# A change to a kernel

A Trainium2 kernel in Tile. Each change is traced through the code before it is run; then its result is given, and at the end why.

## The reference

~~~python
import jax, jax.numpy as jnp
from jax import lax
import numpy as np
D_MODEL = 1024
BATCH = 1
SEQ = 1024
DEPTH = 1
N_SB_HEADS = 8
SB_HEAD_DIM = 64
SB_WIDTH = N_SB_HEADS * SB_HEAD_DIM
POOL_WINDOWS = (2, 4, 8, 16)
N_POOL_GROUPS = len(POOL_WINDOWS)
POOL_GROUP_DIM = 128
POOL_WIDTH = N_POOL_GROUPS * POOL_GROUP_DIM
MIX_WIDTH = SB_WIDTH + POOL_WIDTH
IN_PROJ_WIDTH = 3 * SB_WIDTH + POOL_WIDTH
Q_BLOCK = 128
N_EXPERT_GROUPS = 4
EXPERTS_PER_GROUP = 4
N_EXPERTS = N_EXPERT_GROUPS * EXPERTS_PER_GROUP
TOP_K_IN_GROUP = 2
EXPERT_HIDDEN = 512
DEEPNORM_ALPHA = (2.0 * DEPTH) ** 0.25
DEEPNORM_BETA = (8.0 * DEPTH) ** -0.25
LN_EPS = 1e-5
N_MOD = 6
kernel_name = "hybrid_stickbreak_pool_hmoe_deepnorm_adaln"
def layer_norm(x, gain=None, bias=None):
    xf = x.astype(jnp.float32)
    mu = jnp.mean(xf, axis=-1, keepdims=True)
    var = jnp.mean(jnp.square(xf - mu), axis=-1, keepdims=True)
    y = (xf - mu) * lax.rsqrt(var + LN_EPS)
    if gain is not None:
        y = y * gain.astype(jnp.float32) + bias.astype(jnp.float32)
    return y.astype(x.dtype)
def stick_breaking_attention(q, k, v):
    seq = q.shape[2]
    scale = SB_HEAD_DIM ** -0.5
    outs = []
    for blk in range(seq // Q_BLOCK):
        start = blk * Q_BLOCK
        end = start + Q_BLOCK
        qb = q[:, :, start:end]
        kb = k[:, :, :end]
        vb = v[:, :, :end]
        z = jnp.einsum('bhqd,bhkd->bhqk', qb, kb).astype(jnp.float32) * scale
        q_pos = start + jnp.arange(Q_BLOCK)[:, None]
        k_pos = jnp.arange(end)[None, :]
        causal = k_pos < q_pos
        log_beta = jnp.where(causal, jax.nn.log_sigmoid(z), -jnp.inf)
        log_not_beta = jnp.where(causal, jax.nn.log_sigmoid(-z), 0.0)
        after = lax.cumsum(log_not_beta, axis=3, reverse=True) - log_not_beta
        att = jnp.exp(log_beta + after)
        outs.append(jnp.einsum('bhqk,bhkd->bhqd', att.astype(vb.dtype), vb))
    return jnp.concatenate(outs, axis=2)
def causal_pool_minus_self(xg, window):
    seq = xg.shape[1]
    xf = xg.astype(jnp.float32)
    cs = jnp.cumsum(xf, axis=1)
    lag = jnp.pad(cs, ((0, 0), (window, 0), (0, 0)))[:, :seq]
    count = jnp.minimum(jnp.arange(seq) + 1, window).astype(jnp.float32)
    mean = (cs - lag) / count[None, :, None]
    return (mean - xf).astype(xg.dtype)
def multiscale_pool(p, w_pool, pool_scale):
    b, s, _ = p.shape
    groups = [causal_pool_minus_self(p[..., g * POOL_GROUP_DIM:(g + 1) * POOL_GROUP_DIM], w)
              for g, w in enumerate(POOL_WINDOWS)]
    pooled = jnp.stack(groups, axis=2)
    mixed = jnp.einsum('bsgc,gce->bsge', pooled, w_pool).reshape(b, s, POOL_WIDTH)
    return mixed * pool_scale
def hierarchical_moe(u, w_rg, b_rg, w_re, b_re, w_gate, w_up, w_down):
    t, d = u.shape
    g_logits = (u @ w_rg).astype(jnp.float32) + b_rg.astype(jnp.float32)
    g_prob = jax.nn.softmax(g_logits, axis=-1)
    g_p, g_idx = lax.top_k(g_prob, 1)
    e_logits = ((u @ w_re).astype(jnp.float32) + b_re.astype(jnp.float32)).reshape(
        t, N_EXPERT_GROUPS, EXPERTS_PER_GROUP)
    e_sel = jnp.take_along_axis(e_logits, g_idx[:, :, None], axis=1)[:, 0]
    e_top, e_idx = lax.top_k(e_sel, TOP_K_IN_GROUP)
    e_w = jax.nn.softmax(e_top, axis=-1) * g_p
    expert_id = g_idx * EXPERTS_PER_GROUP + e_idx
    combine = jnp.sum(jax.nn.one_hot(expert_id, N_EXPERTS, dtype=jnp.float32) * e_w[..., None],
                      axis=1)
    y = jnp.zeros((t, d), jnp.float32)
    for e in range(N_EXPERTS):
        h = jax.nn.silu(u @ w_gate[e]) * (u @ w_up[e])
        y = y + combine[:, e:e + 1] * (h @ w_down[e]).astype(jnp.float32)
    return y.astype(u.dtype)
def setup_inputs(seed: int = 0) -> dict:
    key = jax.random.key(seed)
    ks = jax.random.split(key, 20)
    f32 = jnp.float32
    n = lambda k, shape, s: jax.random.normal(k, shape, f32) * s
    d = D_MODEL
    w_in = n(ks[4], (DEPTH, d, IN_PROJ_WIDTH), d ** -0.5)
    v_cols = jnp.zeros((IN_PROJ_WIDTH,), f32).at[2 * SB_WIDTH:3 * SB_WIDTH].set(1.0)
    w_in = w_in * (1.0 + (DEEPNORM_BETA - 1.0) * v_cols)
    return {
        "x": n(ks[0], (BATCH, SEQ, d), 1.0),
        "c": n(ks[1], (BATCH, d), 1.0),
        "w_ada": n(ks[2], (DEPTH, d, N_MOD * d), 0.1 * d ** -0.5),
        "b_ada": n(ks[3], (DEPTH, N_MOD * d), 0.01),
        "w_in": w_in,
        "w_pool": n(ks[5], (DEPTH, N_POOL_GROUPS, POOL_GROUP_DIM, POOL_GROUP_DIM), POOL_GROUP_DIM ** -0.5),
        "pool_scale": 1.0 + n(ks[6], (DEPTH, POOL_WIDTH), 0.05),
        "w_out": n(ks[7], (DEPTH, MIX_WIDTH, d), DEEPNORM_BETA * MIX_WIDTH ** -0.5),
        "ln1_g": 1.0 + n(ks[8], (DEPTH, d), 0.02),
        "ln1_b": n(ks[9], (DEPTH, d), 0.02),
        "w_router_group": n(ks[10], (DEPTH, d, N_EXPERT_GROUPS), d ** -0.5),
        "b_router_group": n(ks[11], (DEPTH, N_EXPERT_GROUPS), 0.01),
        "w_router_expert": n(ks[12], (DEPTH, d, N_EXPERTS), d ** -0.5),
        "b_router_expert": n(ks[13], (DEPTH, N_EXPERTS), 0.01),
        "w_gate": n(ks[14], (DEPTH, N_EXPERTS, d, EXPERT_HIDDEN), d ** -0.5),
        "w_up": n(ks[15], (DEPTH, N_EXPERTS, d, EXPERT_HIDDEN), DEEPNORM_BETA * d ** -0.5),
        "w_down": n(ks[16], (DEPTH, N_EXPERTS, EXPERT_HIDDEN, d), DEEPNORM_BETA * EXPERT_HIDDEN ** -0.5),
        "ln2_g": 1.0 + n(ks[17], (DEPTH, d), 0.02),
        "ln2_b": n(ks[18], (DEPTH, d), 0.02),
    }
def reference(x, c, w_ada, b_ada, w_in, w_pool, pool_scale, w_out, ln1_g, ln1_b,
              w_router_group, b_router_group, w_router_expert, b_router_expert,
              w_gate, w_up, w_down, ln2_g, ln2_b):
    b, s, d = x.shape
    heads = lambda t: t.reshape(b, s, N_SB_HEADS, SB_HEAD_DIM).transpose(0, 2, 1, 3)
    for layer in range(DEPTH):
        mod = jax.nn.silu(c) @ w_ada[layer] + b_ada[layer]
        shift1, scale1, gate1, shift2, scale2, gate2 = [m[:, None, :] for m in jnp.split(mod, N_MOD, axis=-1)]
        u = layer_norm(x) * (1.0 + scale1) + shift1
        proj = u @ w_in[layer]
        q, k, v, p = jnp.split(proj, [SB_WIDTH, 2 * SB_WIDTH, 3 * SB_WIDTH], axis=-1)
        o_sb = stick_breaking_attention(heads(q), heads(k), heads(v))
        o_sb = o_sb.transpose(0, 2, 1, 3).reshape(b, s, SB_WIDTH)
        o_pool = multiscale_pool(p, w_pool[layer], pool_scale[layer])
        mixed = jnp.concatenate([o_sb, o_pool], axis=-1) @ w_out[layer]
        x = layer_norm(DEEPNORM_ALPHA * x + (1.0 + gate1) * mixed, ln1_g[layer], ln1_b[layer])
        u = layer_norm(x) * (1.0 + scale2) + shift2
        y = hierarchical_moe(u.reshape(b * s, d), w_router_group[layer], b_router_group[layer],
                             w_router_expert[layer], b_router_expert[layer],
                             w_gate[layer], w_up[layer], w_down[layer]).reshape(b, s, d)
        x = layer_norm(DEEPNORM_ALPHA * x + (1.0 + gate2) * y, ln2_g[layer], ln2_b[layer])
    return x
_drawn_inputs = setup_inputs
def setup_inputs(seed=0):
    import zlib
    import numpy as np
    out = dict(_drawn_inputs(seed))
    spreads = {}
    factors = {'b_ada': 6.167,
     'pool_scale': 3.402,
     'ln1_g': 24.574,
     'ln1_b': 23.372,
     'b_router_group': 200.0,
     'b_router_expert': 200.0,
     'ln2_g': 23.757,
     'ln2_b': 23.998,
     'w_router_expert': 19.226,
     'w_router_group': 6.523,
     'w_gate': 5.814,
     'w_up': 5.431,
     'w_down': 5.434}
    for name, (base, spread) in spreads.items():
        noise = np.random.default_rng([zlib.crc32(name.encode()), seed]).standard_normal(out[name].shape)
        drawn = base * np.exp(spread * noise) if base else spread * noise
        out[name] = __import__('jax').numpy.asarray(drawn.astype(out[name].dtype))
    for name, factor in factors.items():
        out[name] = (out[name] * factor).astype(out[name].dtype)
    return out
~~~

## The kernel

This version passes the check below. Parts that the changes do not touch are left out, as marked.

~~~python
from contextlib import ExitStack
import numpy as np
import concourse.bass as bass
import concourse.tile as tile
from concourse import mybir
from concourse._compat import with_exitstack
F32 = mybir.dt.float32
F32R = mybir.dt.float32r
BF16 = mybir.dt.bfloat16
I32 = mybir.dt.int32
AF = mybir.ActivationFunctionType
OP = mybir.AluOpType
PSUM = bass.MemoryType.PSUM
DRAM = bass.MemoryType.DRAM
P = 128
S = 1024
D = 1024
NT = S // P
KC = D // P
HD = 64
HB = 64
PICK = (mybir.EngineType.Pool, lambda nc: nc.gpsimd)
HALF = (slice(0, HD), slice(HD, P))
TG = 2
NPAIR = 4
# ... lines 26 to 34 left out
L2 = 1
L4 = 2
NB = 2
PY = 1
PT = 0.0
NFILL = 47
NSB = NFILL - 2
# ... lines 42 to 47 left out
PRE = 0
# ... lines 49 to 55 left out
LS = 800
BS1 = 14
BR1 = 2
BS2 = 16
BR2 = 2
BATCH = ((1, 0), (3, 2), (5, 4), (6, 6), (7, 7))
ADA = (0, 2, 4, 6, 8, 11, 14, 17, 20)
# ... lines 63 to 74 stand in the diff
FL = 2
UP = tuple(range(8))
DN = tuple(range(7, -1, -1))
ORDERS = (UP, UP, DN, DN)
WINDOWS = (2, 4, 8, 16)
def row_bcast(ap, n, off=0):
    return bass.AP(tensor=ap.tensor, offset=ap.offset + off, ap=[[0, P], [1, n]])
@with_exitstack
def hybrid_layer(ctx: ExitStack, tc: tile.TileContext, x, c, w_ada, b_ada, w_qk, w_v, w_p, w_pool,
                 pool_scale, w_out, ln1_g, ln1_b, w_r, b_r, w_moe, ln2_g, ln2_b, eye, out):
    nc = tc.nc
    consts = ctx.enter_context(tc.tile_pool(name="consts", bufs=1))
    dram = ctx.enter_context(tc.tile_pool(name="dram", bufs=1, space=DRAM))
    pss = ExitStack()
    ps = pss.enter_context(tc.tile_pool(name="ps", bufs=2, space=PSUM))
    ybuf = dram.tile([S, D], F32, name="ybuf")
    u2d = dram.tile([S, D], F32, name="u2d")
# ... lines 92 to 96 left out
    ident = consts.tile([P, P], F32, name="ident")
    nc.sync.dma_start(ident, eye)
    tri = consts.tile([P, P], BF16, name="tri")
    nc.vector.tensor_scalar(tri, diff, 0.0, None, op0=OP.is_gt)
    mlim = consts.tile([P, P], F32, name="mlim")
    nc.vector.tensor_scalar(mlim, tri, -0.5, 3.0e38, op0=OP.add, op1=OP.mult)
    zcol = consts.tile([P, 1], F32, name="zcol")
    nc.gpsimd.memset(zcol, 0.0)
# ... lines 105 to 117 left out
    def after(a, b, c=mybir.DependencyClass.NoSync):
        tc.add_manual_dep(b.ins, a.ins.name, mybir.DependencyInfo(c, mybir.DependencyReason.DATA), reason="order")
    def layer_norm_stats(src, st):
# ... lines 121 to 126 left out
        nc.vector.tensor_scalar(rs, mv[:, 1:2], EPS, None, op0=OP.add)
        nc.gpsimd.tensor_tensor(rs, rs, nhalf, op=OP.pow)
        return mv[:, 0:1], rs
    low, attn, ph = ExitStack(), ExitStack(), ExitStack()
    hold = ctx.enter_context(tc.tile_pool(name="hold", bufs=1))
    arena = hold.tile([P, 4, D], F32, name="arena")
    mixT = hold.tile([P, KC, S], F32, name="mixT")
    if True:
        up = ph.enter_context(tc.tile_pool(name="up", side="right", bufs=1))
        uh = up.tile([P, KC, S], F32R, name="uh")
        ul = up.tile([P, KC, S], F32R, name="ul")
        wi = ph.enter_context(tc.tile_pool(name="wi", side="right", bufs=2))
        sgl = [None]
        def load_w(src, raw=None, m="av"):
            raw_first = raw is not None
            if raw is None:
# ... lines 143 to 145 left out
            if m[0] == "a":
                ih = nc.scalar.activation(h, raw, AF.Copy)
                if raw_first and SGA:
                    after(sgl[0], ih)
            elif m[0] == "v":
                nc.vector.tensor_copy(h, raw)
            else:
                nc.gpsimd.tensor_copy(h, raw)
            l = wi.tile([P, KC, P], F32R, name="wl")
            (nc.vector if m[1] == "v" else nc.gpsimd).tensor_sub(l, raw, h)
# ... lines 156 to 167 stand in the diff
            Q[cpair] = qk.tile([P, S], F32, name="q")
# ... lines 169 to 176 stand in the diff
                                           accum_out=mod[:, d:d + 1])
        with ExitStack() as p1:
            wvp = p1.enter_context(tc.tile_pool(name="wvp", side="right", bufs=1))
            wvl = wvp.tile([P, KC, 512], F32R, name="wvl")
            wvh = wvp.tile([P, KC, 512], F32R, name="wvh")
            def v_mm(pv, i, k):
                ts = slice(i * P, (i + 1) * P)
                nc.tensor.matmul(pv, uh[:, k, ts], wvh[:, k], start=k == 0, stop=False)
                nc.tensor.matmul(pv, uh[:, k, ts], wvl[:, k], start=False, stop=False)
                nc.tensor.matmul(pv, ul[:, k, ts], wvh[:, k], start=False, stop=k == KC - 1)
            def half_mm(k, n, zqk, pv):
                cs = slice(n * 512, (n + 1) * 512)
# ... lines 189 to 194 left out
            def modulate(k, n):
                cs = slice(n * 512, (n + 1) * 512)
                s1, h1 = mod[:, 8 + k:9 + k], mod[:, k:k + 1]
                nc.scalar.activation(uh[:, k, cs], xT[:, k, cs], AF.Identity, bias=h1, scale=s1)
                nc.vector.tensor_scalar(xT[:, k, cs], xT[:, k, cs], s1, h1, op0=OP.mult, op1=OP.add)
                (nc.vector if (k, n) in ULV else nc.gpsimd).tensor_sub(ul[:, k, cs], xT[:, k, cs], uh[:, k, cs])
            def accumulators():
                zqk, zv = ps.tile([P, 1024], F32, name="zz"), ps.tile([P, 1024], F32, name="zz")
                return zqk, [ps.tile([P, 512], F32, name="mm") for _ in range(2)] + [zv[:, :512], zv[:, 512:]]
            xT = mixT
            with ExitStack() as p0:
                adap = p0.enter_context(tc.tile_pool(name="adap", bufs=AB))
                st = p0.enter_context(tc.tile_pool(name="st", bufs=3))
# ... lines 208 to 210 left out
                nc.scalar.activation(sc, cc, AF.Sigmoid)
                nc.vector.tensor_mul(sc, sc, cc)
                cb = adap.tile([P, KC, P], F32, name="wada")
                nc.vector.tensor_copy(cb, sc[:, :, None].to_broadcast([P, KC, P]))
                pz = ps.tile([P, 1024], F32, name="zz")
                for k in range(KC):
                    nc.tensor.matmul(pz[:, k * P:(k + 1) * P], cb[:, k], ident, start=True, stop=True)
                if SGD:
                    nc.vector.tensor_copy(sg, pz)
                else:
                    sgl[0] = nc.scalar.activation(sg, pz, AF.Copy)
                def x_tile(i):
                    xt = arena[:, i] if i < 4 else adap.tile([P, D], F32, name="wada")
                    nc.sync.dma_start(xt, x[i * P:(i + 1) * P])
                    mean, rs = layer_norm_stats(xt, st)
                    nb = st.tile([P, 1], F32, name="nb")
                    if XN[i] != "a":
                        nc.vector.tensor_scalar(nb, mean, -1.0, None, op0=OP.mult)
                        eng = nc.gpsimd if XN[i] == "p" else nc.vector
                        eng.tensor_scalar(xt, xt, nb, rs, op0=OP.add, op1=OP.mult)
                    else:
                        nc.vector.tensor_scalar(nb, mean, rs, -1.0, op0=OP.mult, op1=OP.mult)
                        nc.scalar.activation(xt, xt, AF.Identity, bias=nb, scale=rs)
                    for g in range(2):
                        pt = ps.tile([P, 4, P], F32, name="tr")
                        for j in range(4):
                            nc.tensor.transpose(pt[:, j], xt[:, (4 * g + j) * P:(4 * g + j + 1) * P], ident)
                        dst = xT[:, 4 * g:4 * g + 4, i * P:(i + 1) * P]
                        if (i, g) in XD:
                            nc.vector.tensor_copy(dst, pt)
                        else:
                            ev = nc.scalar.activation(dst, pt, AF.Copy)
# ... lines 243 to 255 left out
                for k in range(KC):
# ... lines 257 to 260 left out
                    ada(8 + k, arena[:, k % 4] if k >= 4 else adap.tile([P, D], F32, name="wada"))
                    ada(k, adap.tile([P, D], F32, name="wada"))
# ... lines 263 to 267 left out
                    nc.scalar.activation(wvh[:, k], wvr, AF.Copy)
                    nc.gpsimd.tensor_sub(wvl[:, k], wvr, wvh[:, k])
                    nc.vector.tensor_scalar(mod[:, 8 + k:9 + k], mod[:, 8 + k:9 + k], 1.0, None, op0=OP.add)
# ... lines 271 to 274 left out
            V = ctx.enter_context(tc.tile_pool(name="vp", bufs=1)).tile([P, NPAIR, NT, P], F32, name="V")
            qk0 = low.enter_context(tc.tile_pool(name="qk0", bufs=1))
            qe, ke = new_q(0), new_k(0)
            def evacuate(n, zqk, pv):
                cs = slice(n * 512, (n + 1) * 512)
                qe(zqk[:, :512], cs)
                ke(zqk[:, 512:], cs)
                for i in range(4):
                    nc.scalar.activation(V[:, :, 4 * n + i], pv[i].rearrange("p (c t) -> p c t", c=NPAIR), AF.Copy)
# ... lines 284 to 286 left out
            zqk, pv = accumulators()
            for k in range(KC):
                modulate(k, 1)
                half_mm(k, 1, zqk, pv)
                for d in range(16 + ADA[k], 16 + ADA[k + 1]):
                    ada(d, arena[:, d % 4])
            evacuate(1, zqk, pv)
# ... lines 294 to 384 stand in the diff
            pT = pp.tile([P, S], F32, name="pT")
            wpl = pp.tile([P, P], F32, name="wpl")
            nc.sync.dma_start(wpl, w_pool[:, g])
            yield from proj_steps(wf, lambda p, cs: nc.scalar.activation(pT[:, cs], p, AF.Copy))
            side.append(pool_tail(g, pT, wpl))
        def pool_tail(g, pT, wpl):
            w = WINDOWS[g]
            cur, step = pT, 1
            sa = mixT[:, 4 + g]
            nc.gpsimd.tensor_copy(sa[:, S - 1:], pT[:, S - 1:])
            while step < w:
                n2 = S - step
                for a in range(0, n2, 344):
                    b = min(a + 344, n2)
                    nc.gpsimd.tensor_add(sa[:, a:b], cur[:, a:b], cur[:, a + step:b + step])
                cur = sa
                step *= 2
                yield
            for a in range(0, S, 512):
                cs = slice(a, a + 512)
                b = min(a + 512, S - w)
                nc.gpsimd.tensor_scalar(sa[:, a:b], sa[:, a:b], 1.0 / w, None, op0=OP.mult)
                if b < a + 512:
                    nc.gpsimd.tensor_mul(sa[:, b:S], sa[:, b:S], rcnt[:, 16 - w:])
# ... lines 409 to 411 left out
            for n in range(2):
                cs = slice(n * 512, (n + 1) * 512)
                pm = ps.tile([P, 512], F32, name="mm")
                nc.tensor.matmul(pm, wpl, sa[:, cs], start=True, stop=True)
                nc.scalar.activation(mixT[:, 4 + g, cs], pm, AF.Copy, scale=pscale[:, g:g + 1])
        side = []
        def proj_steps(wf, evac):
            h, l = wf
            for n in range(2):
                cs = slice(n * 512, (n + 1) * 512)
                po = ps.tile([P, 512], F32, name="mm")
# ... lines 423 to 429 left out
        def fillers():
            seq = FILL
            wn = w_first
            for n, f in enumerate(seq):
                wf = wn
                if n + 1 < len(seq):
                    wn = load_f(seq[n + 1])
                if isinstance(f, int):
                    yield from pool_group(f, wf)
# ... lines 439 to 480 stand in the diff
            nc.vector.tensor_scalar(mod[:, a:a + 8], mod[:, a:a + 8], 1.0, None, op0=OP.add)
        nc.vector.tensor_scalar(mod[:, 40:48], mod[:, 40:48], 1.0, None, op0=OP.add)
        pt = ps.tile([P, 512], F32, name="tr")
        nc.tensor.transpose(pt[:32, :P], mod[:, 16:48], ident)
        rowsb = consts.tile([P, P], F32, name="rowsb")
        nc.scalar.activation(rowsb[:32], pt[:32, :P], AF.Copy)
        nc.sync.dma_start(modrow[:], rowsb[:32])
        pps.close()
        ph.close()
    vrow = [V[:, r].rearrange("p n t -> p (n t)") for r in range(NPAIR)]
# ... lines 491 to 493 left out
    p3 = p3s.enter_context(tc.tile_pool(name="p3", side="right", bufs=1))
    wos = ExitStack()
    wo = wos.enter_context(tc.tile_pool(name="wo", side="right", bufs=1))
# ... lines 497 to 500 left out
    def load_wout(ks):
        for k in ks:
            wt = (vrow[0], vrow[1], sg)[k % 3]
            nc.sync.dma_start(wt, w_out[:, k])
            nc.scalar.activation(woh[:, k], wt, AF.Copy)
            (nc.gpsimd if k in WOP else nc.vector).tensor_sub(wol[:, k], wt, woh[:, k])
    load_wout(range(WO[0]))
# ... lines 508 to 530 left out
    L = rt.tile([P, NT, 20], F32, name="L")
# ... lines 532 to 534 left out
    for p, r in enumerate(TURNS):
# ... lines 536 to 540 left out
    for r in range(2):
        nc.gpsimd.iota(tok_i[:, r:r + 1], pattern=[[0, 1]], base=ORDERS[3][NT - 1 - r] * P - NOTOK, channel_multiplier=1)
    nc.vector.tensor_copy(tok, tok_i)
    pay = rt.tile([P, NT, 2, 2], F32, name="pay")
    for n, i in enumerate(ORDERS[3]):
        nc.gpsimd.iota(pay.bitcast(I32)[:, n, :, 0], pattern=[[0, 2]], base=i * P, channel_multiplier=1)
    slot = rt.tile([P, NT, 2], I32, name="slot")
    mcum = rt.tile([P, NT + 1, 16], BF16, name="mcum")
    nc.vector.memset(mcum[:, 0], 0.0)
    rank_of, cntf = L[0:1, 3, :ND], L[0:1, 4, :NE]
    perm, cntp = (L.bitcast(I32)[0:1, r, :ND] for r in (5, 6))
    nc.vector.memset(T, 0.0)
    nc.vector.memset(Ti[:, :, 0], NOTOK)
# ... lines 554 to 561 stand in the diff
        nc.vector.tensor_scalar(var, var, scale, EPS, op0=OP.mult, op1=OP.add)
        nc.gpsimd.tensor_tensor(var, var, nhalf, op=OP.pow)
    def square_sum(xt, nm):
        sq = p3.tile([P, 1], F32, name="sq", bufs=2)
        junk = p3.tile([P, D], BF16, name="junk")
        nc.scalar.activation(junk, xt, AF.Square, bias=nm, accum_out=sq)
        inv_std(sq, 1.0 / D)
        return sq
    def bn_sum(xt):
        bn = p3.tile([P, 2, 6], F32, name="bn")
        for h in range(2):
            nc.vector.bn_stats(bn[:, h], xt[:, h * 512:(h + 1) * 512])
        mv = p3.tile([P, 2], F32, name="mv", bufs=2)
        nc.vector.bn_aggr(mv, bn.rearrange("p a b -> p (a b)"))
        nc.vector.tensor_scalar(mv[:, 0:1], mv[:, 0:1], -1.0, None, op0=OP.mult)
        inv_std(mv[:, 1:2], 1.0)
        return mv[:, 0:1], mv[:, 1:2]
    def affine(xt, nm, rs, g, b, cut, order=lambda *a: None):
        v, p = slice(0, cut), slice(cut, D)
        order("d", nc.vector.scalar_tensor_tensor(xt[:, v], xt[:, v], nm, g[:, v], op0=OP.add, op1=OP.mult))
        nc.vector.scalar_tensor_tensor(xt[:, v], xt[:, v], rs, b[:, v], op0=OP.mult, op1=OP.add)
        order("p", nc.gpsimd.tensor_scalar(xt[:, p], xt[:, p], nm, rs, op0=OP.add, op1=OP.mult))
        nc.gpsimd.tensor_mul(xt[:, p], xt[:, p], g[:, p])
        nc.gpsimd.tensor_add(xt[:, p], xt[:, p], b[:, p])
    def wout_pre(n):
        ts = slice(order[n] * P, (order[n] + 1) * P)
        nc.sync.dma_start(XR[n % 3], x[ts])
        for ks in (slice(0, 3), slice(4, 8)):
            split_mix(n, ks)
    def split_mix(n, ks):
        ts = slice(order[n] * P, (order[n] + 1) * P)
        mh = MH[n % 2]
        nc.scalar.activation(mh[:, ks], mixT[:, ks, ts], AF.Copy)
        nc.vector.tensor_sub(ML[n % 2][:, ks], mixT[:, ks, ts], mh[:, ks])
    def wout_mm(n):
        ts = slice(order[n] * P, (order[n] + 1) * P)
        mh, ml, xt = MH[n % 2], ML[n % 2], XR[n % 3]
        split_mix(n, slice(3, 4))
        if n + 1 < NT:
# ... lines 601 to 604 left out
        hs = p3.tile([P, 2], F32, name="hs", bufs=2)
        ks = (0, 1, 2, 4, 5, 6, 7, 3)
        for h in range(2):
            cs = slice(h * 512, (h + 1) * 512)
            pm = ps.tile([P, 512], F32, name="mm")
            for k in ks:
                nc.tensor.matmul(pm, mh[:, k], woh[:, k, cs], start=k == ks[0], stop=False)
                nc.tensor.matmul(pm, mh[:, k], wol[:, k, cs], start=False, stop=False)
                nc.tensor.matmul(pm, ml[:, k], woh[:, k, cs], start=False, stop=k == ks[-1])
# ... lines 614 to 616 left out
            nc.vector.scalar_tensor_tensor(xt[:, cs], xt[:, cs], ALPHA, pm, op0=OP.mult, op1=OP.add,
                                           accum_out=hs[:, h:h + 1])
            yield
        last = n == NT - 1
        if last:
            nm, rs = bn_sum(xt)
        else:
            nm = p3.tile([P, 1], F32, name="nm", bufs=2)
            nc.vector.tensor_scalar(nm, hs[:, 0:1], hs[:, 1:2], -1.0 / D, op0=OP.add, op1=OP.mult)
            rs = square_sum(xt, nm)
        affine(xt, nm, rs, g1, b1, SPLIT)
        sx = p3.tile([P, 1], F32, name="sx", bufs=2)
        nc.scalar.activation(AX, xt, AF.Copy, scale=ALPHA, accum_out=sx)
        nc.sync.dma_start(ybuf[ts], AX)
        if last:
            nm, rs = bn_sum(xt)
        else:
            nm = p3.tile([P, 1], F32, name="nm", bufs=2)
            nc.vector.tensor_scalar(nm, sx, -1.0 / (D * ALPHA), None, op0=OP.mult)
            rs = square_sum(xt, nm)
        affine(xt, nm, rs, sc2, h2, SPLIT)
        nc.sync.dma_start(u2d[ts], xt)
    turned = []
    def wout_tail(n):
# ... lines 641 to 643 left out
        for g in range(2):
            if n >= NT - 2:
                pt = ps.tile([P, KC, P], F32, name="zz")[:, :4]
            else:
                pt = ps.tile([P, 4, P], F32, name="tr")
# ... lines 649 to 654 left out
        pr = ps.tile([P, 512], F32, name="tr")
# ... lines 656 to 659 left out
        pr2 = ps.tile([P, 512], F32, name="tr")
# ... lines 661 to 665 left out
    def route(j0, j1):
# ... lines 667 to 696 left out
        nc.scalar.activation(gy, gx, AF.Sigmoid, scale=-1.0)
# ... lines 698 to 715 left out
        pr = ps.tile([P, 512], F32, name="tr")
# ... lines 717 to 734 left out
        for j in range(j0, j1):
            for ch in range(2):
# ... lines 737 to 741 left out
                scatters.append(st)
# ... lines 743 to 746 left out
    def rank_experts(m):
        pc = ps.tile([P, 512], F32, name="tr")
        nc.tensor.matmul(pc[:, :16], ones, m, start=True, stop=True)
        key = L[0:1, 0, :ND]
        g = p3.tile([P, D], BF16, name="junk").bitcast(F32)[0:1, :ND * ND].rearrange("p (a b) -> p a b", a=ND)
        full = [1, ND, ND]
        nc.vector.scalar_tensor_tensor(key, pc[0:1, NS:16], 16.0, eidx[0:1, NS:], op0=OP.mult, op1=OP.add)
        nc.vector.tensor_tensor(g, key[:, None, :].to_broadcast(full), key[:, :, None].to_broadcast(full), op=OP.is_gt)
        nc.vector.tensor_reduce(rank_of, g, axis=mybir.AxisListType.X, op=OP.add)
    def by_place(out, v, g):
        full = [1, ND, ND]
        yield nc.vector.tensor_tensor(g, turn_of[:, :, None].to_broadcast(full), rank_of[:, None, :].to_broadcast(full),
                                op=OP.is_equal)
        nc.vector.tensor_mul(g, g, v[:, None, :].to_broadcast(full))
        with nc.allow_low_precision(reason="small integers"):
            nc.vector.tensor_reduce(out, g, axis=mybir.AxisListType.X, op=OP.add)
    placed = []
    def place(pr, junk, MP, M, i):
        t = lambda name, *sh, dt=F32: p3.tile([P, *sh], dt, name=name)
        X = mybir.AxisListType.X
        rank, row, blk, bo = t("rank", 2, dt=I32), t("row", 2, dt=I32), t("blk", 2, dt=I32), t("bo", 2, NT)
        nc.vector.tensor_mul(M, M, pr[:, None, :16].to_broadcast([P, 2, 16]))
        with nc.allow_low_precision(reason="ranks are small integers"):
            nc.vector.tensor_reduce(rank, M, axis=X, op=OP.add)
        nc.vector.tensor_scalar(row, rank, P - 1, None, op0=OP.bitwise_and)
        nc.vector.tensor_scalar(blk, rank, 7, None, op0=OP.logical_shift_right)
        nc.vector.tensor_tensor(bo, row_i[:, None, :NT].to_broadcast([P, 2, NT]),
                                blk[:, :, None].to_broadcast([P, 2, NT]), op=OP.is_equal)
        if not placed:
            placed.append(ps.tile([P, 512], F32, name="mm")[:, :2 * P].rearrange("p (s c) -> p s c", c=2))
        acc = placed[0]
        B = junk[:, P:3 * P].rearrange("p (b c) -> p b c", b=NT)
        hots = ((rowsb, t("hot", NT, 32)), (junk[:, :P], B))
        for ch, (A, B) in enumerate(hots):
            full = [P, NT, 32]
            nc.vector.tensor_tensor(A, row_i, row[:, ch:ch + 1].to_broadcast([P, P]), op=OP.is_equal)
            nc.vector.tensor_mul(B, bo[:, ch, :, None].to_broadcast(full),
                                 MP[:, ch].rearrange("p e c -> p (e c)")[:, None, :].to_broadcast(full))
            nc.tensor.matmul(acc.rearrange("p s c -> p (s c)"), A, B.rearrange("p b c -> p (b c)"),
                             start=ch == 0 and i == FIRST_PLACED, stop=ch == 1 and i == NT - 1)
        if i < NT - 1:
            return
        nc.vector.tensor_add(T[:, :, 1], T[:, :, 1], acc[:, :, 1])
        return nc.vector.tensor_tensor(Ti[:, :, 0], acc[:, :, 0], Ti[:, :, 0], op=OP.add)
    NL, NH = 11, 3
    RAW = [arena[:, 2 * a:2 * a + 2].rearrange("p a (c n) -> p (a c) n", n=512) for a in range(2)]
    RAW += [mixT[:, 2 * a:2 * a + 2].rearrange("p a (c n) -> p (a c) n", n=512) for a in range(4)]
    def load_group(m):
        e, g = divmod(m, NG)
        gs = slice(g * GRP, (g + 1) * GRP)
# ... lines 797 to 804 left out
    queue = []
    def advance_queue(n):
        while n > 0 and queue:
            if next(queue[0], queue) is queue:
                queue.pop(0)
            n -= 1
    pending = []
    def push(n):
        def gen():
            for i, _ in enumerate(wout_mm(n)):
                if i == RB and pending:
                    next(pending.pop(0))
                if n == NT - 1 and i == TB:
                    wout_tail(n - 1)
                yield
            if 1 <= n < NT - 1 or TB > 3:
                wout_tail(n - 1)
# ... lines 822 to 838 stand in the diff
    wos.close()
    attn.close()
    low.close()
    moe = ExitStack()
    ring = moe.enter_context(tc.tile_pool(name="ring", bufs=1))
    RAW += [ring.tile([P, GRP, 512], F32, name=f"raw{i}") for i in range(len(RAW), NL)]
    LR = [ring.tile([P, GRP, 512], F32R, name=f"LR{i}") for i in range(NH)]
# ... lines 846 to 850 left out
    while pending:
        next(pending.pop(0))
    wout_tail(NT - 1)
    ready = next(pending.pop(0))
    pc = ps.tile([P, 512], F32, name="tr")
    nc.tensor.matmul(pc[:, :16], ones, mcum[:, NT], start=True, stop=True)
# ... lines 857 to 862 left out
    nc.vector.tensor_scalar(nblk, cnt, P - 1, None, op0=OP.add)
# ... lines 864 to 866 left out
    ps = ctx.enter_context(tc.tile_pool(name="ps2", bufs=2, space=PSUM))
    act = moe.enter_context(tc.tile_pool(name="act", bufs=2))
# ... lines 869 to 876 left out
    def split_group(s):
        m = NG * (s // NSP) + s % NSP
        r, l, h = RAW[m % NL], LR[s % NH], HR[s % NH]
        for a in range(2):
            cs = slice(2 * a, 2 * a + 2)
            rnd = note("a", nc.scalar.activation(h[:, cs], r[:, cs], AF.Copy))
# ... lines 883 to 896 left out
    def gather(e, b, rows=P):
        return nc.gpsimd.indirect_dma_start(
            out=XG[2 if b else e % 2][:rows], out_offset=None, in_=u2d[:],
            in_offset=bass.IndirectOffsetOnAxis(ap=slots(e, b, rows)[0], axis=0),
            bounds_check=S - 1, oob_is_err=False)
    def prep(e):
        h, l = XA[e % 2]
        for g in range(2):
            pt = ps.tile([P, 4, P], F32, name="tr")
            for j in range(4):
                nc.tensor.transpose(pt[:, j], XG[e % 2][:, (4 * g + j) * P:(4 * g + j + 1) * P], ident)
            gs = slice(4 * g, 4 * g + 4)
            note("a", nc.scalar.activation(h[:, gs], pt, AF.Copy))
            note("d", nc.vector.tensor_sub(l[:, gs], pt, h[:, gs]))
    def prep_tail():
        for g in range(2):
            pt = ps.tile([P, 4, HB], F32, name="tr")
            for j in range(4):
                nc.tensor.transpose(pt[:, j], XG[2][:HB, (4 * g + j) * P:(4 * g + j + 1) * P], ident[:HB, :HB])
            note("a", nc.scalar.activation(xb[:, 4 * g:4 * g + 4], pt, AF.Copy))
    def fold(t, src):
        nc.scalar.activation(t, src[HB:], AF.Copy)
# ... lines 919 to 937 left out
    def fin_rs(i, nm, var):
        rs, nb = mod[:, 16 + i:17 + i], mod[:, 24 + i:25 + i]
# ... lines 940 to 945 left out
        nc.gpsimd.tensor_tensor(nb, nm, rs, op=OP.mult)
# ... lines 947 to 969 left out
    def expert(e, n_e):
# ... lines 971 to 995 left out
        def rest(t):
            if not last:
                return
            if t == 0:
                nc.sync.dma_start(gb[:, 0], row_bcast(ln2_g, D))
                nc.sync.dma_start(gb[:, 1], row_bcast(ln2_b, D))
                for i in range(NT):
                    whole_of_ybuf(nc.sync.dma_start(YT[i], ybuf[i * P:(i + 1) * P]))
            if t == 1:
                for b in range(2):
                    whole_of_ybuf(nc.gpsimd.indirect_dma_start(
                        out=XG[2 if b else e % 2][:cnts[b]], out_offset=None, in_=ybuf[:],
                        in_offset=bass.IndirectOffsetOnAxis(ap=slots(e, b, cnts[b])[0], axis=0),
                        bounds_check=S - 1, oob_is_err=False))
# ... lines 1010 to 1038 left out
        def turn(b, s):
            n = cnts[b]
            pt = ps.tile([P, 2, P], F32, name="tr")
            for j in range(2):
                nc.tensor.transpose(pt[:, j, :n], s[:, j * P:(j + 1) * P], ident[:n, :n])
            hh = act.tile([P, 2, P], F32, name="hh", bufs=4)[:, :, :n]
            note("a", nc.scalar.activation(hh, pt[:, :, :n], AF.Copy))
            hts[b].append(hh)
        pys = [[], []]
        whole = slice(0, 512)
        parts = [((0, whole), (1, whole))] * 2
        def down(b, g):
            for dh in range(2):
                if g == 0:
                    pys[b].append(ps.tile([P, 512], F32, name="mm", bufs=6))
# ... lines 1054 to 1064 left out
        def finish(b):
# ... lines 1066 to 1070 left out
            for (dh, cs), py in zip(parts[b], pys[b]):
                ys = slice(dh * 512 + cs.start, dh * 512 + cs.stop)
                if n == HB:
                    nc.scalar.activation(y[:n, ys], py[HB:], AF.Copy, scale=gate)
                    nc.vector.scalar_tensor_tensor(y[:n, ys], py[:HB], gate, y[:n, ys], op0=OP.mult, op1=OP.add)
                    nc.vector.tensor_mul(y[:n, ys], y[:n, ys], g2row[:n, ys])
                else:
                    nc.vector.scalar_tensor_tensor(y[:n, ys], py[:, cs], gate, g2row[:n, ys], op0=OP.mult, op1=OP.mult)
# ... lines 1079 to 1083 left out
            nc.vector.tensor_scalar(mv[:, 0:1], mv[:, 0:1], -1.0, None, op0=OP.mult)
            nc.vector.tensor_scalar(mv[:, 1:2], mv[:, 1:2], EPS, None, op0=OP.add)
            nc.gpsimd.tensor_tensor(mv[:, 1:2], mv[:, 1:2], nhalf[:n], op=OP.pow)
            affine(y[:n], mv[:, 0:1], mv[:, 1:2], gb[:n, 0], gb[:n, 1], LS)
        def emit(b):
# ... lines 1089 to 1093 left out
            for (dh, cs), py in zip(parts[b], pys[b]):
                ys = slice(dh * 512 + cs.start, dh * 512 + cs.stop)
                if n == HB:
                    nc.scalar.activation(y[:n, ys], py[HB:], AF.Copy, scale=gate)
                    nc.vector.scalar_tensor_tensor(y[:n, ys], py[:HB], gate, y[:n, ys], op0=OP.mult, op1=OP.add)
                    nc.vector.tensor_mul(y[:n, ys], y[:n, ys], g2row[:n, ys])
                else:
                    nc.vector.scalar_tensor_tensor(y[:n, ys], py[:, cs], gate, g2row[:n, ys], op0=OP.mult, op1=OP.mult)
        def send(b):
            n = cnts[b]
            sc = nc.gpsimd.indirect_dma_start(
                out=out if last else ybuf[:], out_offset=bass.IndirectOffsetOnAxis(ap=slots(e, b, n)[0], axis=0),
                in_=ys_[b][:n], in_offset=None, bounds_check=S - 1, oob_is_err=False,
                **({} if last else dict(compute_op=OP.add)))
            for o in stores if last else ():
                after(o, sc, mybir.DependencyClass.Sync)
            for o in sent[-1]:
                after(o, sc, mybir.DependencyClass.Sync)
            for o in prev:
                tc.declare_no_dep(sc.ins, o.ins, reason="tokens of one expert are distinct")
            prev.append(sc)
# ... lines 1115 to 1121 stand in the diff
            prep_tail()
            pb0 = gate_up_tail(0)
            b0 = gated(1, pb0)
            pb1 = gate_up_tail(1)
            turn(1, b0)
# ... lines 1127 to 1132 stand in the diff
        turn(0, a1)
        down(0, 0)
        down(0, 1)
        new_y(1)
        new_y(0)
        for _ in bulk if last else ():
            pass
# ... lines 1140 to 1148 left out
        sent.append(prev)
# ... lines 1150 to 1161 left out
    for e in range(NE):
        src = cnt[0:1, e:e + 1] if e < NS else cntp[0:1, e - NS:e - NS + 1]
        n_e = nc.values_load(src, min_val=0, max_val=S)
        if e == 0:
            scratch = act.tile([P, D], F32, name="y", bufs=1)[0:1, :2 * ND * ND].rearrange("p (r a b) -> p r a b", r=2, a=ND)
            for r, (o, v) in enumerate(((perm, eidx[0:1, NS:]), (cntp, cntf[:, NS:]))):
                calc = by_place(o, v, scratch[:, r])
                after(ready, next(calc))
                next(calc, None)
        expert(e, n_e)
    def overflow(e, b, done=None):
# ... lines 1173 to 1177 left out
        if done is not None:
            nc.vector.memset(idx[done], NOTOK)
        xo = XG[0]
        nc.gpsimd.indirect_dma_start(out=xo, out_offset=None, in_=u2d[:],
                                     in_offset=bass.IndirectOffsetOnAxis(ap=idx[:, 0:1], axis=0),
                                     bounds_check=S - 1, oob_is_err=False)
# ... lines 1184 to 1186 left out
        for g in range(2):
            pt = ps.tile([P, 4, P], F32, name="tr")
            for j in range(4):
                nc.tensor.transpose(pt[:, j], xo[:, (4 * g + j) * P:(4 * g + j + 1) * P], ident)
            nc.scalar.activation(xf[:, 4 * g:4 * g + 4], pt, AF.Copy)
        hT = XG[1][:, :512].rearrange("p (f t) -> p f t", t=P)
        for half in range(2):
            pg = ps.tile([P, 512], F32, name="mm", bufs=6)
# ... lines 1195 to 1199 left out
            pt = ps.tile([P, 2, P], F32, name="tr")
            for j in range(2):
                nc.tensor.transpose(pt[:, j], sg_[:, j * P:(j + 1) * P], ident)
            nc.scalar.activation(hT[:, 2 * half:2 * half + 2], pt, AF.Copy)
        y = act.tile([P, D], F32, name="y", bufs=1)
        for dh in range(2):
            cs = slice(dh * 512, (dh + 1) * 512)
            py = ps.tile([P, 512], F32, name="mm", bufs=6)
            for f in range(4):
                nc.tensor.matmul(py, hT[:, f], RAW[4 + f // 2][:, 2 * (f % 2) + dh], start=f == 0, stop=f == 3)
            nc.vector.scalar_tensor_tensor(y[:, cs], py, gate, g2row[:, cs], op0=OP.mult, op1=OP.mult)
# ... lines 1211 to 1214 left out
    with tc.If(top > P + HB):
        with tc.For_i(0, NE, 1) as e:
            nb = nc.values_load(nblk[0:1, bass.ds(e, 1)], min_val=0, max_val=NT)
# ... lines 1218 to 1265 left out
def kernel(**inputs):
# ... lines 1267 to 1271 left out
    for name in _INS:
        a = lay[name]
        arrays[f"in_{name}_dram"] = a
        args.append(nc.dram_tensor(f"in_{name}_dram", a.shape, mybir.dt.from_np(a.dtype), kind="ExternalInput").ap())
    args.append(nc.dram_tensor("out_0_dram", (S, D), F32, kind="ExternalOutput").ap())
# ... lines 1277 to 1280 left out
~~~

## The check

Each version is built for the chip and then run in the instruction-level simulator with its race detector on. The run must end, and the outputs must be finite and agree with the reference within bounds. A version can fail by a data race, a semaphore race, a deadlock, NaN or inf, wrong values, a read of memory that it has not written, or a refusal by the build. The simulator fills memory that was never written with NaN and refuses most reads of bytes that still belong to an earlier tile. Tile gives a tile its slot at its first write; tiles of one tag take their slots in the order in which the code first writes them, while other ready work may be reordered; a deadlock over slots is found when the kernel is built.

## Change 1, to the kernel above

~~~diff
--- before.py
+++ after.py
@@ -63,12 +63,12 @@
 AB = 6
 WB = 3
 XA0 = 4
-WO = (0, 3, 6, 8)
+WO = (4, 8)
 WOP = (1, 3, 5, 7)
 WL = (0, 0)
 ULV = ()
 XL = ((), (), (4,), (5,), (6,), (), (7,), ())
-ADA2 = 4
+ADA2 = 2
 FILL = (3, "q1", "k1", 2, "q2", "k2", 1, "q3", 0, "k3")
 FS = 720
 FACT = (1, 3, 4, 5, 6, 7)
@@ -156,12 +156,8 @@
             return h, l
         def evac_q(q):
             return lambda p, cs: nc.scalar.activation(q[:, cs], p, AF.Copy, scale=HD ** -0.5)
-        def evac_k(*kk):
-            def f(p, cs):
-                for k, h, l in zip(kk, HALF, HALF[::-1]):
-                    nc.scalar.activation(k[h, cs], p[h], AF.Copy)
-                    nc.vector.tensor_sub(k[l, cs], p[h], k[h, cs])
-            return f
+        def evac_k(k):
+            return lambda p, cs: nc.scalar.activation(k[:, cs], p, AF.Copy)
         Q, K = {}, {}
         def new_q(cpair):
             qk = qk1 if cpair % 2 else qk0
@@ -169,8 +165,8 @@
             return evac_q(Q[cpair])
         def new_k(cpair):
             qk = qk1 if cpair % 2 else qk0
-            K[cpair] = (qk.tile([P, S], F32R, name="ka"), qk.tile([P, S], F32R, name="kb"))
-            return evac_k(*K[cpair])
+            K[cpair] = qk.tile([P, S], F32, name="k")
+            return evac_k(K[cpair])
         def ada(d, wt):
             nc.sync.dma_start(wt, w_ada[d])
             nc.vector.tensor_tensor_reduce(wt, wt, sg, 1.0, bada[:, d:d + 1], op0=OP.mult, op1=OP.add,
@@ -294,91 +290,63 @@
             w_first = load_f(FILL[0])
         qk1 = low.enter_context(tc.tile_pool(name="qk1", bufs=1))
         ap = attn.enter_context(tc.tile_pool(name="ap", bufs=4))
-        qsp = attn.enter_context(tc.tile_pool(name="qsp", bufs=1))
+        NN = [attn.enter_context(tc.tile_pool(name="n0", bufs=1)).tile([P, 2, S], F32, name="N0")]
         pps = ExitStack()
         pp = pps.enter_context(tc.tile_pool(name="pp", bufs=1))
-        npool = pps.enter_context(tc.tile_pool(name="npool", bufs=NB))
-        QS = []
-        for r in range(2):
-            q = qsp.tile([P, 4, P], F32R, name=f"qs{r}")
-            nc.vector.tensor_copy(q, zcol[:, :, None].to_broadcast([P, 4, P]))
-            QS.append(q)
-        def s0(cp, i):
+        NN.append(pp.tile([P, 2, S], F32, name="N1"))
+        ST = {}
+        def s1(cp, i):
+            nk = S - i * P
             ts = slice(i * P, (i + 1) * P)
-            qs = QS[(cp * NT + i) % 2]
-            q = Q[cp]
-            for hd, r in enumerate(HALF):
-                nc.scalar.activation(qs[r, 2 * hd], q[r, ts], AF.Copy)
-                nc.vector.tensor_sub(qs[r, 2 * hd + 1], q[r, ts], qs[r, 2 * hd])
-                nc.vector.tensor_copy(qs[HALF[1 - hd], 2 * hd], q[r, ts])
-        ST = {}
-        def s1(cp, i, hd):
+            cuts = (0, nk) if nk <= 512 else (0, nk // 2, nk)
+            zs = []
+            for c0, c1 in zip(cuts, cuts[1:]):
+                z = ps.tile([P, 2, 512], F32, name="zz")[:, :, :c1 - c0]
+                for hd, r in enumerate(HALF):
+                    nc.tensor.matmul(z[:, hd], Q[cp][r, ts], K[cp][r, i * P + c0:i * P + c1], start=True, stop=True)
+                zs.append((z, c0, c1))
+            u = units.index((cp, i))
+            ST[cp, i] = zs, arena[:, 2 * (u % 2):2 * (u % 2) + 2], NN[(u + 1) % 2 if u < 3 * NT else 0]
+        def s1b(cp, i):
             nk = S - i * P
-            qs = QS[(cp * NT + i) % 2]
-            kk = K[cp][hd]
-            a = max(0, 512 - nk // 2) if nk > 512 else 0
-            zz = ps.tile([P, 1024], F32, name="zz")[:, a:a + nk]
-            m = min(nk, 512 - a)
-            for c0, c1 in ((0, m), (m, nk)):
-                if c0 < c1:
-                    ks = slice(i * P + c0, i * P + c1)
-                    nc.tensor.matmul(zz[:, c0:c1], qs[:, 2 * hd], kk[:, ks], start=True, stop=False)
-                    nc.tensor.matmul(zz[:, c0:c1], qs[:, 2 * hd + 1], kk[:, ks], start=False, stop=True)
-            t = units.index((cp, i, hd))
-            if t < NSB:
-                E, N = arena[:, t % 4], npool.tile([P, S], F32, name="N")
-            else:
-                E, N = zz, arena[:, t % 4]
-                nc.gpsimd.memset(N[:, 0:1], 0.0)
-            ST[cp, i, hd] = (zz, E, N)
-        def s1b(cp, i, hd):
+            zs, E, N = ST[cp, i]
+            z0 = zs[0][0]
+            nc.vector.tensor_tensor(z0[:, :, :P], z0[:, :, :P], mlim[:, None, :].to_broadcast([P, 2, P]), op=OP.min)
+            for z, c0, c1 in zs:
+                n1 = min(c1, nk - 1)
+                nc.scalar.activation(N[:, :, c0 + 1:n1 + 1], z[:, :, :n1 - c0], AF.Sigmoid, scale=-1.0)
+                nc.scalar.activation(E[:, :, c0:c1], z, AF.Sigmoid)
+        def s2(cp, i):
             nk = S - i * P
-            zz, E, N = ST[cp, i, hd]
-            nc.vector.tensor_tensor(zz[:, :P], zz[:, :P], mlim, op=OP.min)
-            nc.scalar.activation(N[:, 1:nk], zz[:, :nk - 1], AF.Sigmoid, scale=-1.0)
-            nc.scalar.activation(E[:, :nk], zz, AF.Sigmoid)
-        def s2(cp, i, hd):
-            nk = S - i * P
-            zz, E, N = ST[cp, i, hd]
-            nc.vector.tensor_tensor_scan(N[:, 1:nk], N[:, 1:nk], zcol.to_broadcast([P, nk - 1]), 1.0, op0=OP.mult,
-                                         op1=OP.add)
-        def s3(cp, i, hd):
-            nk = S - i * P
-            zz, E, N = ST[cp, i, hd]
-            if E is zz:
-                nc.vector.tensor_mul(N[:, 1:nk], E[:, 1:nk], N[:, 1:nk])
-                ST[cp, i, hd] = (zz, N, N)
-                return
-            cut = max(1, int(nk * PT))
-            if cut > 1:
-                nc.gpsimd.tensor_mul(E[:, 1:cut], E[:, 1:cut], N[:, 1:cut])
-            nc.vector.tensor_mul(E[:, cut:nk], E[:, cut:nk], N[:, cut:nk])
+            zs, E, N = ST[cp, i]
+            for hd in range(2):
+                nc.vector.tensor_tensor_scan(N[:, hd, 1:nk], N[:, hd, 1:nk], zcol.to_broadcast([P, nk - 1]), 1.0,
+                                             op0=OP.mult, op1=OP.add)
+                nc.vector.tensor_mul(E[:, hd, 1:nk], E[:, hd, 1:nk], N[:, hd, 1:nk])
         evn = [0]
-        def s4(cp, i, hd):
+        def s4(cp, i):
             nb = NT - i
-            zz, E, N = ST[cp, i, hd]
-            ATs = []
-            for g in range(0, nb, 4):
-                n = min(4, nb - g)
-                AT = ap.tile([P, 4, P], F32, name="AT", bufs=4)
-                ATs.append(AT)
-                pt = ps.tile([P, 4, P], F32, name="tr")
-                for j in range(n):
-                    nc.tensor.transpose(pt[:, j], E[:, (g + j) * P:(g + j + 1) * P], ident)
-                evn[0] += 1
-                if evn[0] % 2 or cp == NPAIR - 1:
-                    nc.scalar.activation(AT[:, :n], pt[:, :n], AF.Copy)
-                else:
-                    nc.vector.tensor_copy(AT[:, :n], pt[:, :n])
-            ST[cp, i, hd] = ATs
-            if hd == 0:
-                return
+            E = ST.pop((cp, i))[1]
+            ATs = [[], []]
+            for hd in range(2):
+                for g in range(0, nb, 4):
+                    n = min(4, nb - g)
+                    AT = ap.tile([P, 4, P], F32, name="AT", bufs=4)
+                    ATs[hd].append(AT)
+                    pt = ps.tile([P, 4, P], F32, name="tr")
+                    for j in range(n):
+                        nc.tensor.transpose(pt[:, j], E[:, hd, (g + j) * P:(g + j + 1) * P], ident)
+                    evn[0] += 1
+                    if evn[0] % 2 or cp == NPAIR - 1:
+                        nc.scalar.activation(AT[:, :n], pt[:, :n], AF.Copy)
+                    else:
+                        nc.vector.tensor_copy(AT[:, :n], pt[:, :n])
             po = ps.tile([P, 512], F32, name="mm")
             for j in range(nb):
                 for h in range(2):
                     nc.tensor.matmul(po[h * HD:(h + 1) * HD, :P],
                                      V[:, cp, i + j, h * HD:(h + 1) * HD],
-                                     ST[cp, i, h][j // 4][:, j % 4], start=j == 0, stop=j == nb - 1)
+                                     ATs[h][j // 4][:, j % 4], start=j == 0, stop=j == nb - 1)
             nc.vector.tensor_copy(mixT[:, cp, i * P:(i + 1) * P], po[:, :P])
         def pool_group(g, wf):
             w = WINDOWS[g]
@@ -439,42 +407,38 @@
                 else:
                     cp = int(f[1])
                     yield from proj_steps(wf, new_k(cp) if f[0] == "k" else new_q(cp))
-        units = [(cp, i, hd) for cp in range(NPAIR)
-                 for i in ORDERS[cp] for hd in range(2)]
-        def step(t):
-            if t == 0:
-                s0(*units[0][:2])
-            if t < len(units):
-                s1(*units[t])
-            if 0 <= t - L2 < len(units):
-                s2(*units[t - L2])
-                s3(*units[t - L2])
-            if t < len(units):
-                s1b(*units[t])
-                if units[t][2] == 1 and t + 1 < len(units):
-                    s0(*units[t + 1][:2])
-            if 0 <= t - L4 < len(units):
-                s4(*units[t - L4])
+        units = [(cp, i) for cp in range(NPAIR) for i in ORDERS[cp]]
+        def step(u):
+            if u < len(units):
+                s1(*units[u])
+            if 0 < u <= len(units):
+                s2(*units[u - 1])
+            if u < len(units):
+                s1b(*units[u])
         fill = fillers()
-        total = 10 * 48 - PRE
-        nfill = NFILL
-        wsum = sum(NT - units[t][1] + 4 for t in range(nfill))
+        total = 10 * 48
+        nfill = 3 * NT
+        wsum = sum(NT - units[u][1] + 4 for u in range(nfill))
         done, acc = 0, 0.0
-        while done < PRE:
-            done += next(fill)
-        done = 0
-        for t in range(nfill):
-            step(t)
-            if t >= ADA2 and 16 + ADA[8] + t - ADA2 < 48:
-                ada(16 + ADA[8] + t - ADA2, mixT[:, 3 - t % 2])
-            if side and next(side[0], side) is side:
-                side.pop(0)
-            acc += (NT - units[t][1] + 4) / wsum * total
+        for u in range(nfill):
+            step(u)
+            for r in range(2):
+                d = 16 + ADA[8] + 2 * (u - ADA2) + r
+                if u >= ADA2 and d < 48:
+                    ada(d, mixT[:, 3 - r])
+                if side and next(side[0], side) is side:
+                    side.pop(0)
+            acc += (NT - units[u][1] + 4) / wsum * total
             while done < acc:
                 n = next(fill, None)
                 if n is None:
                     break
                 done += n
+            if u:
+                s4(*units[u - 1])
+        while side:
+            if next(side[0], side) is side:
+                side.pop(0)
         for _ in fill:
             pass
         for a in (16, 32):
@@ -554,8 +518,8 @@
     nc.sync.dma_start(table[:].rearrange("(p n) c -> p n c", p=P), T)
     scatters = []
     XR = [vrow[0], vrow[1], Q[2]]
-    MH = [p3.tile([P, KC, P], F32R, name="mh"), K[2][0].rearrange("p (k t) -> p k t", k=KC)]
-    ML = [p3.tile([P, KC, P], F32R, name="ml"), K[2][1].rearrange("p (k t) -> p k t", k=KC)]
+    MH = [p3.tile([P, KC, P], F32R, name=f"mh{r}") for r in range(2)]
+    ML = [p3.tile([P, KC, P], F32R, name="ml"), qk0.tile([P, KC, P], F32R, name="ml1", tag="k")]
     AX = sg
     order = ORDERS[3]
     def inv_std(var, scale):
@@ -822,17 +786,17 @@
             yield 1
         queue.append(gen())
     pushed = 0
-    for t in range(nfill, len(units) + L4):
-        step(t)
-        if t - nfill + 1 < len(WO):
-            load_wout(range(WO[t - nfill], WO[t - nfill + 1]))
-        if t == 6 * NT - 1 + L4:
+    for u in range(nfill, len(units) + 1):
+        step(u)
+        if u - nfill + 1 < len(WO):
+            load_wout(range(WO[u - nfill], WO[u - nfill + 1]))
+        advance_queue(8)
+        s4(*units[u - 1])
+        if u == nfill:
             wout_pre(0)
-        if t - L4 >= 3 * 2 * NT and units[t - L4][2] == 1:
+        else:
             push(pushed)
             pushed += 1
-        if queue:
-            advance_queue(4)
     for m in range(2):
         load_group(m)
     advance_queue(1000)
@@ -1115,7 +1079,6 @@
         rest(0)
         pa0 = gate_up(0)
         a0 = gated(0, pa0)
-        rest(1)
         pa1 = gate_up(1, {MT: lambda: turn(0, a0)})
         a1 = gated(0, pa1)
         with tc.If(n_e > P):
@@ -1127,6 +1090,7 @@
             b1 = gated(1, pb1)
             turn(1, b1)
         newest.clear()
+        rest(1)
         refill(range(NG * e, NG * e + 4))
         if not last:
             prep(e + 1)
~~~

### Trace

1. The hunks, in order.
- Constants: `WO` becomes `(4, 8)`, `ADA2` becomes 2.
- `evac_k`/`new_k`: K is one F32 [P, S] tile, tag "k" in `qk0`/`qk1`; the "ka"/"kb" pair goes.
- Attention block: `qsp`, `npool` and `s0` go; `N0` (pool n0 in `attn`) and `N1` (in `pp`) come; stages handle both heads, with z tiles [P, 2, 512] of tag "zz".
- Driver: 32 units instead of 64, fillers, `ada` and `side` paced per unit, and a new `while side` drain.
- `MH`/`ML`: `mh0`, `mh1` in `p3`; `ml1` takes tag "k" of `qk0`.
- Output loop: `advance_queue(8)` stands before `s4`.
- `rest(1)` moves behind the `tc.If`.

2. K and the score matmul. Does an operand lose half its data? `evac_k` now copies all 128 partitions of the PSUM chunk, and `Q[cp][r, ts]`, `K[cp][r, ...]` take partitions 0–63 or 64–127, one head each. The old `qs` contracted 128 rows; contracting 64 gives the same dot product, now plain F32. Start partitions 0 and 64 are legal row positions. The two heads are different row tiles, which the Trainium skill's PSUM page forbids in one bank at once. `z[:, 0]` and `z[:, 1]` are 512 floats apart, hence one 2 KiB bank each. Distinct banks close the collision.

3. Chunk shapes. nk=1024: cuts (0, 512, 1024), two "zz" tiles. nk=640: (0, 320, 640). nk=512: one chunk. nk=128: one chunk of 128. Every width is at most 512, so no matmul crosses a bank. Two "zz" slots are filled in `s1(u)` and last read in `s1b(u)` of the same step, with only `s2(u-1)` between, which uses no PSUM. No slot cycle arises.

4. Mask and shifted product. `z0[:, :, :P]` has at least 128 columns and is min-ed with `mlim`: one PSUM input, one SBUF input, legal on VectorE. For nk=1024, chunk 0 writes `N[1:513]`, chunk 1 has n1=1023 and writes `N[513:1024]` from 511 columns. For nk=128, `N[1:128]` comes from 127 columns. Is `N[:, hd, 0]` read unwritten? The scan and the multiply start at 1, and column 0 of E needs the factor 1. So that never-written column is never touched.

5. E and N reuse. E is `arena[:, 0:2]` or `arena[:, 2:4]` by parity. `s1b(u)` overwrites what `s4(u-2)` read, and `s4(u-2)` is issued at the end of trip u-1. N: u=0 uses `NN[1]`, u=1 `NN[0]`, u=22 `NN[1]`, u=23 `NN[0]`, and u≥24 `NN[0]`. In step(24), `s2(23)` precedes `s1b(24)`. `N1` lives in `pp`, closed after u=23; its last reader `s2(22)` is in step(23). Accesses stay inside the tiles' lives and their order is tracked.

6. `s4`. At nb=8 there are four AT tiles, exactly bufs=4, all read by this unit's `po` matmuls before the next unit asks. "tr" tiles are evacuated one by one. The two heads write `po` at partitions 0–63 and 64–127, different quadrants, so their `start` flags do not clear each other.

7. Fillers. Weights per head pair sum to 68, total 204. After u=7 acc is 160; "q1" and "k1" end at 144, so `K[1]` exists at u=8. After u=15 acc is 320; "k2" ends at 288. All finish before u=24. `K[2]` replaces `K[0]` in tag "k" after step 240, when `s1(7)` has been issued.

8. `pool_tail` against bufs=1 `pT`/`wpl`. Tightest is group 1: appended after 336 (trip u=17, acc 346), the next `wpl` load comes after 384 (trip u=20, acc 402). Six advances lie between. Its yields are partly left out (lines 409 to 411). The old code finished group 0's tail within the advances t=44 to 46 without a drain, bounding that one at three calls; group 1 doubles once more, about four. Group 0 now gets two calls plus the drain, which runs before `pps.close()`.

9. `ada`. d = 36 + 2(u-2) + r: u=2 gives 36, 37; u=7 gives 46, 47. Scratch is `mixT[:, 3]` and `mixT[:, 2]`, whose real data starts at u=16 and later. The 32 modulation columns are complete before the transpose.

10. Output loop. u=24: `load_wout(4..8)`, `s4(23)`, `wout_pre(0)`, which reads rows 0–2 and 4–7 for block 7; row 2 block 7 came from unit 16. u=25: `s4(24)` writes row 3 block 7, then `push(0)`. u=32 pushes 7: eight pushes. `split_mix(n, slice(3, 4))` runs in the generator, after that unit's `s4`. All weights are loaded by u=24.

11. "mm" slots: could `placed[0]`, an open `pm` and `po` want three of two? The old loop made 4+4 advances between successive `po` requests; the new one makes 8. The interleaving per `po` is unchanged, so a generator finished then is finished now; its yields are left out.

12. `ml1` in tag "k" of `qk0`: 8·128·4 = 4096 bytes, equal to K. `K[2]`'s last reader `s1(23)` is issued earlier. `split_mix` writes rows 0–2, 4–7 and 3 of it before the matmul. `XR`'s `Q[2]` keeps its own tag.

13. Space. Attention: K −8 KiB, qsp −4, N +8 (16 against 8): −4 KiB. Projection phase: K −8, qsp −4, N0 +8, mh +4: 0. While `ring` stands beside `p3`, growth is 4 KiB; that total cannot be formed from the printed lines.

14. `rest(1)`: it overwrites `XG[2]` and `XG[e % 2]` with ybuf rows. Placed after the If, it no longer precedes `prep_tail()`'s read of `XG[2]`, and still precedes `down` and `finish`.

15. No fault was found. The riskiest new access is the pair of row-tiled score matmuls, closed by `z = ps.tile([P, 2, 512], ...)` giving each head its own bank. What stays open is the 4 KiB growth of `p3` beside `ring`. The forecast is a pass.

Verdict before the run: it passes the check (chance of passing: 77 in 100).

### Result

The version passed the check. It also gave the right result on a Trainium2 chip.

## Why change 1 passed

A near version gave wrong values:

~~~text
output 0 (1, 1024, 1024): relative error 3.744e-01 (under 2e-2 is asked for); farthest at (0, 57, 138): -89.10689544677734 for 40.73771667480469
~~~

From that version to this one:

~~~diff
--- before.py
+++ after.py
@@ -64,5 +64,5 @@
 WB = 3
 XA0 = 4
-WO = (0, 5, 8)
+WO = (4, 8)
 WOP = (1, 3, 5, 7)
 WL = (0, 0)
@@ -1080,5 +1080,4 @@
         pa0 = gate_up(0)
         a0 = gated(0, pa0)
-        rest(1)
         pa1 = gate_up(1, {MT: lambda: turn(0, a0)})
         a1 = gated(0, pa1)
@@ -1092,4 +1091,5 @@
             turn(1, b1)
         newest.clear()
+        rest(1)
         refill(range(NG * e, NG * e + 4))
         if not last:
~~~

The fragile place is the buffer `vrow[0]`, which has two uses in the output loop once head pair 0's values in `V[:, 0]` are no longer needed. `load_wout` stages weights in `(vrow[0], vrow[1], sg)[k % 3]`, so k=6 lands in `vrow[0]`. `XR = [vrow[0], vrow[1], Q[2]]` makes the same bytes hold the rows of `x` that `wout_pre(0)` prefetches. With `WO = (4, 8)`, chunks 0–3 load before the loop and 4–7 at u=24, where `load_wout` stands before `wout_pre(0)`. No weight load follows the prefetch.

With `WO = (0, 5, 8)`, chunks 5–7 load at u=25. The k=6 DMA then replaces the `x` rows of `order[0]`, block 7, before `push(0)`. Tile orders these accesses by the code, so no race is reported, only wrong values. The other line that differs, `rest(1)` ahead of the `tc.If`, does not account for the message: the kernel before change 1 has it in that place and passes the check.

The message fits: keys run from `i * P` to S, so the kernel holds the sequence reversed. If the left-out host layout flips rows, token 57 is row 966, inside block 7 (896–1023). One eighth of the tokens being wrong is compatible with 0.374. The passing kernel before this change was protected in the same way: its last load and `wout_pre(0)` both fall at t=49, load first. The rule, that a staging load must not follow a live prefetch into its buffer, comes from the code.

The trace in hindsight. The forecast was right. Step 10 decided the matter only in part: it gives the order `load_wout(4..8)`, `s4(23)`, `wout_pre(0)` correctly, but checks it only for `mixT` rows and weights being ready and never notes that k=6 and `XR[0]` are both `vrow[0]`. Step 15 therefore names the score matmuls as the riskiest access, while the near version broke on the staging buffer. The recounts hold: 160 and 320 filler units, six advances in step 8, eight pushes, 4096 bytes. Steps 8 and 11 rest on left-out yields; the space total in step 13 could not be formed. The result settles these three doubts for this build, and the chip run gave the right result too.

To carry over. When a change moves weight loads across a loop, list every name for each staging buffer and check that no load into it comes after a prefetch whose data is still to be read.
